# A change to a kernel

A Trainium2 kernel in Tile for eight cores. Each change is traced through the code before it is run; then its result is given, and at the end why.

## The inputs

From the reference program:

~~~python
D_MODEL = 1024
BATCH = 1
SEQ = 1024
DEPTH = 2
N_A_LAYERS = DEPTH // 2
N_B_LAYERS = DEPTH - N_A_LAYERS
CHUNK = 128
A_WIDTH = 2 * D_MODEL
A_GROUPS = 8
A_GROUP_CH = A_WIDTH // A_GROUPS
HEAD_DIM = 64
N_Q_HEADS = D_MODEL // HEAD_DIM
N_KV_HEADS = 4
Q_PER_KV = N_Q_HEADS // N_KV_HEADS
B_WIDTH = N_Q_HEADS * HEAD_DIM
KV_WIDTH = N_KV_HEADS * HEAD_DIM
WINDOW = 128
BLOCK = 128
EPS = 1e-6
kernel_name = "yoco_gmlp_swa_sink_hybrid"
_drawn_inputs = setup_float32
def setup_float32(seed: int = 0) -> dict:
    key = jax.random.key(0)
    ks = jax.random.split(key, 20)
    f32 = jnp.float32
    nrm = lambda k, shape, scale: jax.random.normal(k, shape, f32) * scale
    x = jax.random.normal(ks[0], (BATCH, SEQ, D_MODEL), f32)
    a_w_in = nrm(ks[1], (N_A_LAYERS, D_MODEL, 3 * A_WIDTH), D_MODEL ** -0.5)
    a_ln_g = 1.0 + nrm(ks[2], (N_A_LAYERS, A_WIDTH), 0.05)
    a_ln_b = nrm(ks[3], (N_A_LAYERS, A_WIDTH), 0.02)
    a_w_s = nrm(ks[4], (N_A_LAYERS, A_GROUPS, CHUNK, CHUNK), CHUNK ** -0.5)
    a_b_s = 1.0 + nrm(ks[5], (N_A_LAYERS, A_GROUPS, CHUNK), 0.1)
    a_w_out = nrm(ks[6], (N_A_LAYERS, A_WIDTH, D_MODEL), A_WIDTH ** -0.5)
    a_pre_g = 1.0 + nrm(ks[7], (N_A_LAYERS, D_MODEL), 0.05)
    a_post_g = 1.0 + nrm(ks[8], (N_A_LAYERS, D_MODEL), 0.05)
    kv_norm_g = 1.0 + nrm(ks[9], (D_MODEL,), 0.05)
    w_k = nrm(ks[10], (D_MODEL, KV_WIDTH), D_MODEL ** -0.5)
    w_v = nrm(ks[11], (D_MODEL, KV_WIDTH), D_MODEL ** -0.5)
    b_w_in = nrm(ks[12], (N_B_LAYERS, D_MODEL, 2 * B_WIDTH), D_MODEL ** -0.5)
    b_sinks = nrm(ks[13], (N_B_LAYERS, N_Q_HEADS), 0.5)
    b_w_out = nrm(ks[14], (N_B_LAYERS, B_WIDTH, D_MODEL), B_WIDTH ** -0.5)
    b_pre_g = 1.0 + nrm(ks[15], (N_B_LAYERS, D_MODEL), 0.05)
    b_post_g = 1.0 + nrm(ks[16], (N_B_LAYERS, D_MODEL), 0.05)
    return {"x": x, "a_w_in": a_w_in, "a_ln_g": a_ln_g, "a_ln_b": a_ln_b, "a_w_s": a_w_s,
            "a_b_s": a_b_s, "a_w_out": a_w_out, "a_pre_g": a_pre_g, "a_post_g": a_post_g,
            "kv_norm_g": kv_norm_g, "w_k": w_k, "w_v": w_v, "b_w_in": b_w_in, "b_sinks": b_sinks,
            "b_w_out": b_w_out, "b_pre_g": b_pre_g, "b_post_g": b_post_g}
def setup_float32(seed=0):
    import zlib
    import numpy as np
    out = dict(_drawn_inputs(seed))
    spreads = {}
    factors = {'a_ln_b': 5.672}
    for name, (base, spread) in spreads.items():
        noise = np.random.default_rng([zlib.crc32(name.encode()), seed]).standard_normal(out[name].shape)
        drawn = base * np.exp(spread * noise) if base else spread * noise
        out[name] = __import__('jax').numpy.asarray(drawn.astype(out[name].dtype))
    for name, factor in factors.items():
        out[name] = (out[name] * factor).astype(out[name].dtype)
    return out
def setup_inputs():
    return {k: jnp.asarray(v).astype(jnp.bfloat16) for k, v in setup_float32(0).items()}
~~~

## The kernel

This version passes the check below. Parts that the changes do not touch are left out, as marked.

~~~python
import numpy as np
import ml_dtypes
import concourse.bass as bass
from concourse import mybir
from concourse.libnrt import (
    PhysicalAddress,
    get_dma_mask_from_physical,
    logical_to_physical_core_id,
)
AF = mybir.ActivationFunctionType
ALU = mybir.AluOpType
AX = mybir.AxisListType
BF = mybir.dt.bfloat16
F32 = mybir.dt.float32
I16 = mybir.dt.int16
PE = mybir.EngineType.PE
POOL = mybir.EngineType.Pool
P = 128
# ... lines 19 to 27 stand in the diff
    t = np.arange(P)[:, None]
    c = np.arange(P)[None, :]
    ident = (t == c).astype(np.float32)
# ... lines 31 to 50 stand in the diff
    base_np, d_np, rows_np = _consts()
    base_d = nc.inline_tensor(base_np, name="cst_base")
    dist_d = nc.inline_tensor(d_np, name="cst_dist")
    rows_d = nc.inline_tensor(rows_np, name="cst_rows")
    x_d = ins["x"]
    w_in_d = ins["a_w_in"]
    out_d = outs[0]
    pid = nc.sync.snap(nc.sync.partition_id(), min_val=0, max_val=7)
    half = nc.sync.snap(pid % 2, min_val=0, max_val=1)
    peer = nc.sync.snap((pid // 2) * 2 + (1 - half), min_val=0, max_val=7)
    notzero = nc.sync.snap((pid + 7) // 8, min_val=0, max_val=1)
    with (
# ... lines 63 to 79 stand in the diff
                    lg = arm.logical
                    rank = lg % 8
                    for dst_rank, dst_ap, src_ap in make(rank):
                        ph = logical_to_physical_core_id(
                            lg - rank + dst_rank, arm.node_id_4, trn_type="TRN2"
                        )
                        pa_ = PhysicalAddress.from_phys(ph)
                        mask = get_dma_mask_from_physical(int(arm) % 128, ph)
                        cc.remote_dma(
                            dst_ap,
                            src_ap,
                            remote_sem=cc.sems[slot],
                            pid=pa_.pnc,
                            routing_id=pa_.rid,
                            dma_engine_mask=mask,
                        )
# ... lines 96 to 101 stand in the diff
            def rows_of(idx):
                return x_all[bass.ds(idx * P, P), :]
            x_own = sp.tile([P, D], BF, name="x_own")
            x_peer = sp.tile([P, D], BF, name="x_peer")
            base = sp.tile([P, 3 * P], BF, name="base")
            nc.scalar.dma_start(out=base[:], in_=base_d[:, :])
            gr = sp.tile([32, P], BF, name="gr")
# ... lines 109 to 202 stand in the diff
            neghalf = sp.tile([P, 2], F32, name="neghalf")
            nc.gpsimd.memset(neghalf[:], -0.5)
            ones_f = sp.tile([P, P], F32, name="ones_f")
            nc.gpsimd.memset(ones_f[:], 1.0)
# ... lines 207 to 232 stand in the diff
            msx = sp.tile([P, 2], F32, name="msx")
# ... lines 234 to 259 stand in the diff
                nc.vector.tensor_scalar_mul(dg[:], ident_f[:], rstd_x[:, i : i + 1])
                nc.tensor.matmul(rbc[:, i, :], ones_f[:], dg[:], start=True, stop=True)
            hT = sp.tile([P, KT, 2, P], BF, tag="hh", name="hT")
            for q in range(4):
                nc.vector.tensor_tensor(
                    hT[:, q * 2 : q * 2 + 2, :, :].rearrange("p k i t -> p k (i t)"),
                    xTg[:, q * 2 : q * 2 + 2, :, :].rearrange("p k i t -> p k (i t)"),
# ... lines 267 to 272 stand in the diff
                        v_sb[i][:, bass.ts(c, 512)],
                        vps[i][c][:],
                        AF.Gelu_apprx_tanh,
                        scale=rstd_x[:, i : i + 1],
                    )
                    nc.vector.bn_stats(stats[:, i, c, :], v_sb[i][:, bass.ts(c, 512)])
# ... lines 279 to 282 left out
            send(
                0,
                lambda r: [(r ^ 1, st_peer[:], st_own[:])],
                lambda r: 16,
                [st_peer[:]],
            )
            wcT = sp.tile([P, 4, P], BF, name="wcT")
            wps = pb.tile([P, 4, P], BF, tag="b", name="wps")
# ... lines 291 to 295 left out
            rps = pb.tile([1, 512], F32, tag="b", name="rps")
# ... lines 297 to 299 left out
            nc.vector.tensor_copy(trow[0:1, :], rps[:])
            corr = sp.tile([P, KT, P], F32, name="corr")
            for q in range(2):
                cps = pb.tile([P, 4, P], F32, tag="b", name="cps")
                for j in range(4):
                    f = q * 4 + j
                    g = f // 2
                    nc.tensor.matmul(
                        cps[:, j, :],
                        brow[:, bass.ts(f, P)],
                        trow[:, bass.ts(g, P)],
                        start=True,
# ... lines 312 to 317 stand in the diff
                ps = pb.tile([P, 2, 256], F32, tag="b", name=name)
                for j in range(2):
                    f = 2 * f2 + j
                    for k in range(KT):
                        nc.tensor.matmul(
                            ps[:, j, :],
                            w[:, k, bass.ts(f, P)],
                            hT[:, k, :, :].rearrange("p i t -> p (i t)"),
                            start=(k == 0),
                            stop=(k == KT - 1),
                        )
                return ps
# ... lines 330 to 413 left out
            def yprod(f2):
# ... lines 415 to 423 left out
                for i, dst in ((1, y_send[q]), (0, y_own[q])):
                    nc.vector.tensor_tensor(
                        dst[:, o : o + 2, :],
                        us[:, :, bass.ts(i, P)],
                        a_sb[:, :, bass.ts(i, P)],
                        ALU.mult,
# ... lines 430 to 435 left out
            send(1, lambda r: [(r ^ 1, y_peer[0][:], y_send[0][:])], lambda r: 16, [y_peer[0][:]])
            uz(2)
            yprod(2)
# ... lines 439 to 462 stand in the diff
                    a[:], ss[:, 0:1], ss[:, 1:2], D * EPS, ALU.add, ALU.add
                )
                r = sp.tile([P, 1], F32, name=name + "_r")
# ... lines 466 to 525 stand in the diff
                    kvps[:], hTk[:, k, :], wkv[:, k, :], start=(k == 0), stop=(k == KT - 1)
                )
            kv = sp.tile([P, 768], BF, name="kv")
            nc.vector.tensor_scalar_mul(
                kv[:, 0:512].rearrange("p (j u d) -> p j u d", j=4, u=2),
                kvps[:, 0:256]
                .rearrange("p (j d) -> p j d", j=4)
                .unsqueeze(2)
                .to_broadcast([P, 4, 2, 64]),
                rh32[:, 0:1],
            )
            nc.scalar.activation(kv[:, 512:768], kvps[:, 256:512], AF.Copy, scale=rh32[:, 0:1])
            send(
                3,
                lambda r: [((r + 1) % 8, kv_prev[:], kv[:])],
# ... lines 541 to 557 stand in the diff
                        nc.tensor.matmul(
                            qps[:, j, :],
                            wq[:, k, bass.ts(p, P)],
                            hTq[:, k, :],
# ... lines 562 to 583 stand in the diff
                        zp[:],
                        hTq[:, k, :],
                        wzb[:, k, bass.ts(c, 512)],
                        start=(k == 0),
                        stop=(k == KT - 1),
                    )
                tz = rp.tile([P, 512], BF, tag="tz", name="tz")
                nc.scalar.activation(tz[:], zp[:], AF.Tanh, scale=rh16[:, 0:1])
                nc.vector.scalar_tensor_tensor(
                    sz[:, c * 8 : c * 8 + 8, :].rearrange("p h d -> p (h d)"),
                    tz[:],
                    1.0,
                    zp[:],
# ... lines 597 to 724 stand in the diff
            nc.vector.tensor_scalar_mul(ro32[:], ro[:], 32.0)
            fin = sp.tile([P, D], BF, name="fin")
            for c in range(2):
                nc.vector.scalar_tensor_tensor(
                    fin[:, bass.ts(c, 512)],
                    og[:, bass.ts(c, 512)],
                    ro32[:, 0:1],
                    h1[:, bass.ts(c, 512)],
# ... lines 733 to 747 stand in the diff
~~~

## The check

Each version is built for the chip and then run in the instruction-level simulator with its race detector on. The run must end, and the outputs must be finite and agree with the reference within bounds. A version can fail by a data race, a semaphore race, a deadlock, NaN or inf, wrong values, a read of memory that it has not written, or a refusal by the build. The simulator fills memory that was never written with NaN and refuses most reads of bytes that still belong to an earlier tile. Tile gives a tile its slot at its first write; tiles of one tag take their slots in the order in which the code first writes them, while other ready work may be reordered; a deadlock over slots is found when the kernel is built.

## Change 1, to the kernel above

~~~diff
--- before.py
+++ after.py
@@ -19,9 +19,10 @@
 D = 1024
 KT = 8
 EPS = 1e-6
+DEPTH = 3
 NH = 16
 SLOPES = [2.0 ** (-8.0 * (h + 1) / NH) for h in range(NH)]
-BIG = -1.0e30
+BIG = 1.0e30
 def input_shard_spec():
     return {}
 def _consts():
@@ -31,20 +32,14 @@
     triu = (t <= c).astype(np.float32)
     prevm = (c > t).astype(np.float32)
     base = np.concatenate([ident, triu, prevm], axis=1)
-    own = np.where(c <= t, -(t - c), 0).astype(np.float32)
-    prev = np.where(c > t, -(P + t - c), 0).astype(np.float32)
-    prev0 = np.full((P, P), BIG, np.float32)
-    d = np.stack(
-        [
-            np.concatenate([own, prev0, own, prev0], axis=1),
-            np.concatenate([own, prev, own, prev], axis=1),
-        ]
-    )
+    near = np.where(c <= t, t - c, P + t - c).astype(np.float32)
+    first = np.where(c <= t, t - c, BIG).astype(np.float32)
+    d = np.stack([first, near])
     rows = np.zeros((P, 2 * NH + 8), np.float32)
     rows[:, 0:NH] = np.array(SLOPES)[None, :]
     for p in range(8):
-        rows[0:64, NH + p] = 0.125 / SLOPES[2 * p]
-        rows[64:128, NH + p] = 0.125 / SLOPES[2 * p + 1]
+        rows[0:64, NH + p] = -0.125 / SLOPES[2 * p]
+        rows[64:128, NH + p] = -0.125 / SLOPES[2 * p + 1]
     return base.astype(ml_dtypes.bfloat16), d.astype(ml_dtypes.bfloat16), rows
 def kernel(tc, ins, outs):
     nc = tc.nc
@@ -63,17 +58,17 @@
         tc.sbuf_pool(name="w", bufs=1) as wp,
         tc.sbuf_pool(name="s", bufs=1) as sp,
         tc.sbuf_pool(name="r", bufs=2) as rp,
-        tc.psum_pool(name="pa", bufs=4) as pa,
+        tc.psum_pool(name="pa", bufs=2) as pa,
         tc.psum_pool(name="pb", bufs=4) as pb,
     ):
         st_peer = sp.tile([P, 4], F32, name="st_peer")
         y_peer = [sp.tile([P, 4, P], BF, name=f"y_peer{i}") for i in range(2)]
         kv_prev = sp.tile([P, 768], BF, name="kv_prev")
-        gath = sp.tile([P, 8, D], BF, name="gath")
+        gath = [sp.tile([P, D], BF, name=f"gath{i}") for i in range(1, 8)]
         with tc.collective(
             replica_groups=[list(range(8))],
-            shared_outs=[st_peer[:], y_peer[0][:], y_peer[1][:], kv_prev[:], gath[:]],
-            sems=5,
+            shared_outs=[st_peer[:], y_peer[0][:], y_peer[1][:], kv_prev[:]] + [g[:] for g in gath],
+            sems=11,
         ) as cc:
             def send(slot, make, recv=None, acquire=()):
                 for arm in tc.SwitchCoreId([POOL], n=256):
@@ -96,6 +91,28 @@
                     inc = recv(rank)
                     if inc:
                         cc.wait_inc(cc.sems[slot], inc, acquire=list(acquire))
+            def final_gather(fin):
+                for arm in tc.SwitchCoreId([POOL], n=256):
+                    lg = arm.logical
+                    rank = lg % 8
+                    if rank:
+                        ph = logical_to_physical_core_id(
+                            lg - rank, arm.node_id_4, trn_type="TRN2"
+                        )
+                        pa_ = PhysicalAddress.from_phys(ph)
+                        cc.remote_dma(
+                            gath[rank - 1][:],
+                            fin[:],
+                            remote_sem=cc.sems[3 + rank],
+                            pid=pa_.pnc,
+                            routing_id=pa_.rid,
+                            dma_engine_mask=get_dma_mask_from_physical(int(arm) % 128, ph),
+                        )
+                    else:
+                        for q in range(1, 8):
+                            cc.wait_inc(
+                                cc.sems[3 + q], n_eng(0, q), acquire=[gath[q - 1][:]]
+                            )
             def n_eng(a, b):
                 return 16 if (a // 4) == (b // 4) else 8
             x_all = x_d[0]
@@ -109,94 +126,111 @@
             nc.scalar.dma_start(
                 out=gr[0:8, :], in_=ins["a_pre_g"][0].rearrange("(k p) -> k p", p=P)
             )
-            nc.sync.dma_start(out=x_own[:], in_=rows_of(pid))
-            nc.sync.dma_start(out=x_peer[:], in_=rows_of(peer))
+            nc.scalar.dma_start(
+                out=gr[16:24, :], in_=ins["kv_norm_g"].rearrange("(k p) -> k p", p=P)
+            )
+            nc.scalar.dma_start(
+                out=gr[24:32, :], in_=ins["b_pre_g"][0].rearrange("(k p) -> k p", p=P)
+            )
+            big = []
+            def ld(out, in_):
+                inst = nc.sync.dma_start(out=out, in_=in_)
+                ins_ = inst.ins
+                if len(big) >= DEPTH:
+                    tc.add_manual_dep(
+                        ins_,
+                        big[-DEPTH].name,
+                        mybir.DependencyInfo(
+                            mybir.DependencyClass.Sync, mybir.DependencyReason.DATA
+                        ),
+                        reason="bounded load depth",
+                    )
+                big.append(ins_)
             wv = wp.tile([P, KT, D], BF, tag="w0", name="wv")
             wu = wp.tile([P, KT, D], BF, tag="w1", name="wu")
             wz = wp.tile([P, KT, D], BF, tag="w2", name="wz")
             w_in_k = w_in_d[0].rearrange("(k p) n -> p k n", p=P)
-            for k in range(0, KT, 2):
+            def ld_v(k):
                 nc.sync.dma_start(
-                    out=wv[:, k : k + 2, :],
-                    in_=w_in_k[:, k : k + 2, bass.ds(half * D + 2 * D, D)],
-                )
+                    out=wv[:, k, :],
+                    in_=w_in_k[:, k, bass.ds(half * D + 2 * D, D)],
+                )
+            nc.sync.dma_start(out=x_own[:], in_=rows_of(pid))
+            ld_v(0)
+            nc.sync.dma_start(out=x_peer[:], in_=rows_of(peer))
+            for k in range(1, KT):
+                ld_v(k)
             nc.sync.dma_start(
                 out=gr[8:16, :],
                 in_=ins["a_ln_g"][0, bass.ds(half * D, D)].rearrange("(k p) -> k p", p=P),
             )
-            nc.scalar.dma_start(
-                out=gr[16:24, :], in_=ins["kv_norm_g"].rearrange("(k p) -> k p", p=P)
-            )
-            nc.scalar.dma_start(
-                out=gr[24:32, :], in_=ins["b_pre_g"][0].rearrange("(k p) -> k p", p=P)
-            )
+            ws = sp.tile([P, 4, P], BF, name="ws")
+            brow = sp.tile([2, D], BF, name="brow")
+            trow = sp.tile([2, 512], BF, name="trow")
+            nc.gpsimd.memset(brow[:], 1.0)
             rows = sp.tile([P, 2 * NH + 8], F32, name="rows")
             nc.scalar.dma_start(out=rows[:], in_=rows_d[:, :])
-            ws = sp.tile([P, 4, P], BF, name="ws")
+            def ld_u(f):
+                ld(
+                    wu[:, :, bass.ts(f, 256)],
+                    w_in_k[:, :, bass.ds(half * D + f * 256, 256)],
+                )
+            def ld_z(f):
+                ld(
+                    wz[:, :, bass.ts(f, 256)],
+                    w_in_k[:, :, bass.ds(half * D + 4 * D + f * 256, 256)],
+                )
+            ld_u(0)
+            ld_z(0)
             nc.sync.dma_start(
                 out=ws[:],
                 in_=ins["a_w_s"][0, bass.ds(half * 4, 4)].rearrange("g t s -> t g s"),
             )
-            brow = sp.tile([2, D], BF, name="brow")
-            trow = sp.tile([2, 512], BF, name="trow")
-            nc.vector.memset(brow[:], 1.0)
             nc.sync.dma_start(out=brow[0:1, :], in_=ins["a_ln_b"][:, bass.ds(half * D, D)])
             nc.sync.dma_start(
                 out=trow[1:2, :],
                 in_=ins["a_b_s"][0, bass.ds(half * 4, 4)].rearrange("(o g) t -> o (g t)", o=1),
             )
-            dist = sp.tile([P, 512], BF, name="dist")
-            nc.sync.dma_start(
-                out=dist[:],
-                in_=dist_d[bass.ds(notzero, 1)].rearrange("o p n -> (o p) n"),
-            )
-            for c in range(2):
-                nc.sync.dma_start(
-                    out=wu[:, :, bass.ts(c, 512)],
-                    in_=w_in_k[:, :, bass.ds(half * D + c * 512, 512)],
-                )
-                nc.sync.dma_start(
-                    out=wz[:, :, bass.ts(c, 512)],
-                    in_=w_in_k[:, :, bass.ds(half * D + 4 * D + c * 512, 512)],
-                )
+            for f in range(1, 4):
+                ld_u(f)
+                ld_z(f)
             wo = wp.tile([P, 16, D], BF, name="wo")
             wo_d = ins["a_w_out"][0]
             for hh in range(2):
                 hs = half if hh == 0 else 1 - half
-                for q in range(2):
-                    nc.sync.dma_start(
-                        out=wo[:, hh * 8 + q * 4 : hh * 8 + q * 4 + 4, :],
-                        in_=wo_d[bass.ds(hs * D + q * 512, 512), :].rearrange(
+                for q in range(4):
+                    ld(
+                        wo[:, hh * 8 + q * 2 : hh * 8 + q * 2 + 2, :],
+                        wo_d[bass.ds(hs * D + q * 256, 256), :].rearrange(
                             "(f p) n -> p f n", p=P
                         ),
                     )
             gpa = sp.tile([P, D], BF, name="gpa")
             gpb = sp.tile([P, D], BF, name="gpb")
-            nc.sync.dma_start(out=gpa[:], in_=ins["a_post_g"][0].partition_broadcast(P))
+            ld(gpa[:], ins["a_post_g"][0].partition_broadcast(P))
             wkv = wp.tile([P, KT, 512], BF, name="wkv")
+            ld(wkv[:, :, 0:256], ins["w_k"].rearrange("(k p) n -> p k n", p=P))
+            ld(wkv[:, :, 256:512], ins["w_v"].rearrange("(k p) n -> p k n", p=P))
+            dist = sp.tile([P, P], BF, name="dist")
+            sink = sp.tile([P, NH], BF, name="sink")
             nc.sync.dma_start(
-                out=wkv[:, :, 0:256], in_=ins["w_k"].rearrange("(k p) n -> p k n", p=P)
-            )
-            nc.sync.dma_start(
-                out=wkv[:, :, 256:512], in_=ins["w_v"].rearrange("(k p) n -> p k n", p=P)
-            )
+                out=dist[:],
+                in_=dist_d[bass.ds(notzero, 1)].rearrange("o p n -> (o p) n"),
+            )
+            nc.sync.dma_start(out=sink[:], in_=ins["b_sinks"][0].partition_broadcast(P))
             wq = wp.tile([P, KT, D], BF, tag="w0", name="wq")
             wzb = wp.tile([P, KT, D], BF, tag="w1", name="wzb")
             b_in_k = ins["b_w_in"][0].rearrange("(k p) n -> p k n", p=P)
-            for c in range(4):
-                nc.sync.dma_start(
-                    out=(wq if c < 2 else wzb)[:, :, bass.ts(c % 2, 512)],
-                    in_=b_in_k[:, :, bass.ts(c, 512)],
-                )
-            sink = sp.tile([P, NH], BF, name="sink")
-            nc.sync.dma_start(out=sink[:], in_=ins["b_sinks"][0].partition_broadcast(P))
-            nc.sync.dma_start(out=gpb[:], in_=ins["b_post_g"][0].partition_broadcast(P))
+            for c in range(8):
+                ld(
+                    (wq if c < 4 else wzb)[:, :, bass.ts(c % 4, 256)],
+                    b_in_k[:, :, bass.ts(c, 256)],
+                )
             wob = wp.tile([P, KT, D], BF, tag="w2", name="wob")
             wob_k = ins["b_w_out"][0].rearrange("(k p) n -> p k n", p=P)
-            for c in range(2):
-                nc.sync.dma_start(
-                    out=wob[:, c * 4 : c * 4 + 4, :], in_=wob_k[:, c * 4 : c * 4 + 4, :]
-                )
+            for c in range(4):
+                ld(wob[:, c * 2 : c * 2 + 2, :], wob_k[:, c * 2 : c * 2 + 2, :])
+            ld(gpb[:], ins["b_post_g"][0].partition_broadcast(P))
             ident = base[:, 0:P]
             triu = base[:, P : 2 * P]
             prevm = base[:, 2 * P : 3 * P]
@@ -207,26 +241,34 @@
             ones_b = sp.tile([P, 1], BF, name="ones_b")
             nc.gpsimd.memset(ones_b[:], 1.0)
             ident_f = sp.tile([P, P], F32, name="ident_f")
+            tiny = sp.tile([P, 4], F32, name="tiny")
+            warm = sp.tile([P, 512], BF, name="warm")
+            nc.vector.memset(warm[:], 0.0)
+            nc.vector.memset(tiny[:], 0.0)
+            nc.scalar.activation(tiny[:, 0:1], tiny[:, 1:2], AF.Gelu_apprx_tanh)
+            wm = pb.tile([P, 512], F32, tag="b", name="wm")
+            for _ in range(6):
+                nc.tensor.matmul(wm[:], warm[:, 0:P], warm[:], start=True, stop=True)
+            nc.vector.tensor_copy(tiny[:, 2:3], wm[:, 0:1])
             gains = sp.tile([P, 32], F32, name="gains")
             gps = pb.tile([P, 32], BF, tag="b", name="gps")
             nc.tensor.transpose(gps[:, 0:8], gr[0:8, :], ident[0:8, 0:8])
             nc.vector.tensor_copy(gains[:, 0:8], gps[:, 0:8])
-            sq = rp.tile([P, D], BF, tag="sq", name="sq")
             ssx = sp.tile([P, 2], F32, name="ssx")
             rstd_x = sp.tile([P, 2], F32, name="rstd_x")
             xTg = sp.tile([P, KT, 2, P], BF, tag="xs", name="xTg")
             for i, xt in enumerate((x_own, x_peer)):
-                xps = pb.tile([P, KT, P], BF, tag="b", name="xps")
-                for k in range(KT):
-                    nc.tensor.transpose(xps[:, k, :], xt[:, bass.ts(k, P)], ident)
                 sq = rp.tile([P, D], BF, tag="sq", name="sq")
                 nc.scalar.activation(
                     sq[:], xt[:], AF.Square, accum_out=ssx[:, i : i + 1]
                 )
                 for q in range(2):
+                    xps = pb.tile([P, 4, P], BF, tag="b", name="xps")
+                    for k in range(4):
+                        nc.tensor.transpose(xps[:, k, :], xt[:, bass.ts(q * 4 + k, P)], ident)
                     nc.vector.tensor_tensor(
                         xTg[:, q * 4 : q * 4 + 4, i, :],
-                        xps[:, q * 4 : q * 4 + 4, :],
+                        xps[:],
                         gains[:, q * 4 : q * 4 + 4].unsqueeze(2).to_broadcast([P, 4, P]),
                         ALU.mult,
                     )
@@ -234,26 +276,24 @@
             nc.vector.tensor_scalar(msx[:], ssx[:], 1.0 / D, EPS, ALU.mult, ALU.add)
             nc.gpsimd.tensor_tensor(rstd_x[:], msx[:], neghalf[:], ALU.pow)
             nc.vector.tensor_copy(ident_f[:], ident)
-            gps2 = pb.tile([P, 32], BF, tag="b", name="gps2")
-            nc.tensor.transpose(gps2[:, 0:32], gr[0:32, :], ident[0:32, 0:32])
-            nc.vector.tensor_copy(gains[:, 8:32], gps2[:, 8:32])
             stats = sp.tile([P, 2, 2, 6], F32, name="stats")
             st_own = sp.tile([P, 4], F32, name="st_own")
             v_sb = [sp.tile([P, D], BF, name=f"v_sb{i}") for i in range(2)]
             vps = [
-                [pa.tile([P, 512], F32, tag="a", name=f"vps{i}{c}") for c in range(2)]
+                [pa.tile([P, 512], F32, tag="ac"[i], name=f"vps{i}{c}") for c in range(2)]
                 for i in range(2)
             ]
-            for k in range(KT):
-                for i in range(2):
-                    for c in range(2):
-                        nc.tensor.matmul(
-                            vps[i][c][:],
-                            xTg[:, k, i, :],
-                            wv[:, k, bass.ts(c, 512)],
-                            start=(k == 0),
-                            stop=(k == KT - 1),
-                        )
+            def v_mm(k, i, c):
+                nc.tensor.matmul(
+                    vps[i][c][:],
+                    xTg[:, k, i, :],
+                    wv[:, k, bass.ts(c, 512)],
+                    start=(k == 0),
+                    stop=(k == KT - 1),
+                )
+            for k, i in ((0, 0), (1, 0), (0, 1), (1, 1), (2, 0), (2, 1), (3, 0), (3, 1)):
+                for c in range(2):
+                    v_mm(k, i, c)
             rbc = pb.tile([P, 2, P], F32, tag="b", name="rbc")
             for i in range(2):
                 dg = rp.tile([P, P], F32, tag="dg", name="dg")
@@ -267,6 +307,17 @@
                     rbc[:].rearrange("p i t -> p (i t)").unsqueeze(1).to_broadcast([P, 2, 256]),
                     ALU.mult,
                 )
+            gps2 = pb.tile([P, 32], BF, tag="b", name="gps2")
+            nc.tensor.transpose(gps2[:, 0:32], gr[0:32, :], ident[0:32, 0:32])
+            nc.vector.tensor_copy(gains[:, 8:32], gps2[:, 8:32])
+            for k in range(4, 6):
+                for i in range(2):
+                    for c in range(2):
+                        v_mm(k, i, c)
+            for i in range(2):
+                for c in range(2):
+                    for k in range(6, 8):
+                        v_mm(k, i, c)
             for i in range(2):
                 for c in range(2):
                     nc.scalar.activation(
@@ -312,6 +363,10 @@
                         stop=True,
                     )
                 nc.scalar.mul(corr[:, q * 4 : q * 4 + 4, :], cps[:], 0.5)
+            ssxe = sp.tile([P, 1], F32, name="ssxe")
+            nc.vector.tensor_scalar_add(ssxe[:], ssx[:, 0:1], D * EPS)
+            nsink = sp.tile([P, NH], F32, name="nsink")
+            nc.gpsimd.tensor_scalar_mul(nsink[:], sink[:], -1.0)
             ghalf = sp.tile([P, 8], F32, name="ghalf")
             nc.vector.tensor_scalar_mul(ghalf[:], gains[:, 8:16], 0.5)
             def uz_mm(w, f2, name):
@@ -439,24 +494,44 @@
             uz(3)
             yprod(3)
             send(2, lambda r: [(r ^ 1, y_peer[1][:], y_send[1][:])], lambda r: 16, [y_peer[1][:]])
-            yps = [pa.tile([P, 512], F32, tag="a", name=f"yps{c}") for c in range(2)]
+            nc.scalar.activation(tiny[:, 0:1], tiny[:, 1:2], AF.Exp)
+            yps = [pa.tile([P, 512], F32, tag="c", name=f"yps{c}") for c in range(2)]
             ysrc = [y_own[0], y_own[1], y_peer[0], y_peer[1]]
             ssy = sp.tile([P, 2], F32, name="ssy")
             yg = sp.tile([P, D], BF, name="yg")
+            hps = [pb.tile([P, 4, P], F32, tag="b", name=f"hps{q}") for q in range(2)]
+            for n, y4 in enumerate(ysrc):
+                for c in range(2):
+                    for f in range(4):
+                        nc.tensor.matmul(
+                            yps[c][:],
+                            y4[:, f, :],
+                            wo[:, n * 4 + f, bass.ts(c, 512)],
+                            start=(n == 0 and f == 0),
+                            stop=(n == 3 and f == 3),
+                        )
+                if n == 0:
+                    for k in range(KT):
+                        nc.tensor.matmul(
+                            hps[k // 4][:, k % 4, :],
+                            x_own[:, bass.ts(k, P)],
+                            ident,
+                            start=True,
+                            stop=False,
+                            skip_group_check=True,
+                        )
+            xy2 = sp.tile([P, 2], F32, name="xy2")
+            yy = sp.tile([P, 2], F32, name="yy")
             for c in range(2):
-                for f in range(16):
-                    nc.tensor.matmul(
-                        yps[c][:],
-                        ysrc[f // 4][:, f % 4, :],
-                        wo[:, f, bass.ts(c, 512)],
-                        start=(f == 0),
-                        stop=(f == 15),
-                    )
                 sqy = rp.tile([P, 512], BF, tag="sq", name="sqy")
                 nc.scalar.activation(sqy[:], yps[c][:], AF.Square, accum_out=ssy[:, c : c + 1])
                 nc.vector.tensor_tensor(
                     yg[:, bass.ts(c, 512)], yps[c][:], gpa[:, bass.ts(c, 512)], ALU.mult
                 )
+                sqg = rp.tile([P, 512], BF, tag="sq", name="sqg")
+                nc.scalar.activation(
+                    sqg[:], yg[:, bass.ts(c, 512)], AF.Square, accum_out=yy[:, c : c + 1]
+                )
             def rms_from(ss, name):
                 a = sp.tile([P, 1], F32, name=name + "_a")
                 nc.vector.tensor_scalar(
@@ -466,60 +541,63 @@
                 nc.gpsimd.tensor_tensor(r[:], a[:], neghalf[:, 0:1], ALU.pow)
                 return r
             ry = rms_from(ssy, "ry")
+            for c in range(2):
+                sqx = rp.tile([P, 512], BF, tag="sqx", name="sqx")
+                nc.vector.tensor_tensor_reduce(
+                    sqx[:],
+                    x_own[:, bass.ts(c, 512)],
+                    yg[:, bass.ts(c, 512)],
+                    2.0,
+                    0.0 if c == 0 else xy2[:, 0:1],
+                    ALU.mult,
+                    ALU.add,
+                    xy2[:, c : c + 1],
+                )
+            yys = sp.tile([P, 1], F32, name="yys")
+            nc.vector.tensor_tensor(yys[:], yy[:, 0:1], yy[:, 1:2], ALU.add)
+            dgy = sp.tile([P, P], BF, name="dgy")
+            nc.vector.tensor_scalar(dgy[:], ident, ry[:, 0:1], 32.0, ALU.mult, ALU.mult)
             ry32 = sp.tile([P, 1], F32, name="ry32")
             nc.vector.tensor_scalar_mul(ry32[:], ry[:], 32.0)
-            dgy = sp.tile([P, P], BF, name="dgy")
-            nc.vector.tensor_scalar_mul(dgy[:], ident, ry32[:, 0:1])
+            ssh = sp.tile([P, 2], F32, name="ssh")
+            nc.vector.tensor_scalar(
+                ssh[:, 0:1], yys[:], ry32[:, 0:1], xy2[:, 1:2], ALU.mult, ALU.add
+            )
+            nc.vector.tensor_scalar(
+                ssh[:, 1:2], ssh[:, 0:1], ry32[:, 0:1], ssxe[:, 0:1], ALU.mult, ALU.add
+            )
+            rh = sp.tile([P, 1], F32, name="rh")
+            nc.gpsimd.tensor_tensor(rh[:], ssh[:, 1:2], neghalf[:, 0:1], ALU.pow)
             hkq = sp.tile([P, 2, KT, P], BF, tag="hh", name="hkq")
             hTk = hkq[:, 0]
             hTq = hkq[:, 1]
             for q in range(2):
-                hps = pb.tile([P, 4, P], F32, tag="b", name="hps")
                 for j in range(4):
                     k = q * 4 + j
                     nc.tensor.matmul(
-                        hps[:, j, :], x_own[:, bass.ts(k, P)], ident, start=True, stop=False
-                    )
-                    nc.tensor.matmul(
-                        hps[:, j, :], yg[:, bass.ts(k, P)], dgy[:], start=False, stop=True
-                    )
+                        hps[q][:, j, :],
+                        yg[:, bass.ts(k, P)],
+                        dgy[:],
+                        start=False,
+                        stop=True,
+                        skip_group_check=True,
+                    )
+            for q in range(2):
                 nc.vector.tensor_tensor(
                     hTk[:, q * 4 : q * 4 + 4, :],
-                    hps[:],
+                    hps[q][:],
                     gains[:, 16 + q * 4 : 20 + q * 4].unsqueeze(2).to_broadcast([P, 4, P]),
                     ALU.mult,
                 )
                 for j in range(4):
                     k = q * 4 + j
                     nc.scalar.activation(
-                        hTq[:, k, :], hps[:, j, :], AF.Copy, scale=gains[:, 24 + k : 25 + k]
-                    )
-            h1 = sp.tile([P, D], F32, name="h1")
-            ssh = sp.tile([P, 2], F32, name="ssh")
-            for c in range(2):
-                nc.vector.scalar_tensor_tensor(
-                    h1[:, bass.ts(c, 512)],
-                    yg[:, bass.ts(c, 512)],
-                    ry32[:, 0:1],
-                    x_own[:, bass.ts(c, 512)],
-                    ALU.mult,
-                    ALU.add,
-                )
-                sqh = rp.tile([P, 512], BF, tag="sq", name="sqh")
-                nc.scalar.activation(
-                    sqh[:], h1[:, bass.ts(c, 512)], AF.Square, accum_out=ssh[:, c : c + 1]
-                )
-            rh = rms_from(ssh, "rh")
+                        hTq[:, k, :], hps[q][:, j, :], AF.Copy, scale=gains[:, 24 + k : 25 + k]
+                    )
             rh32 = sp.tile([P, 1], F32, name="rh32")
             nc.vector.tensor_scalar_mul(rh32[:], rh[:], 32.0)
             rh16 = sp.tile([P, 1], F32, name="rh16")
             nc.vector.tensor_scalar_mul(rh16[:], rh[:], 16.0)
-            dgh = rp.tile([P, P], F32, tag="dg", name="dgh")
-            nc.vector.tensor_scalar_mul(dgh[:], ident_f[:], rh32[:, 0:1])
-            rbh = pb.tile([P, P], F32, tag="b", name="rbh")
-            nc.tensor.matmul(rbh[:], ones_f[:], dgh[:], start=True, stop=True)
-            rbh_sb = sp.tile([P, P], F32, name="rbh_sb")
-            nc.scalar.copy(rbh_sb[:], rbh[:])
             kvps = pa.tile([P, 512], F32, tag="a", name="kvps")
             for k in range(KT):
                 nc.tensor.matmul(
@@ -541,17 +619,15 @@
                 lambda r: n_eng(r, (r + 7) % 8),
                 [kv_prev[:]],
             )
-            kT = sp.tile([P, 4, 2, P], BF, name="kT")
-            vd = sp.tile([P, 256], BF, name="vd")
-            def kt_part(src, u):
-                kps = pb.tile([P, 4, P], BF, tag="b", name="kps")
-                for j in range(4):
-                    nc.tensor.transpose(kps[:, j, :], src[:, bass.ts(j, P)], ident)
-                nc.vector.tensor_copy(kT[:, :, u, :], kps[:])
-            kt_part(kv, 0)
+            srh = sp.tile([P, NH], F32, name="srh")
+            nc.vector.tensor_scalar_mul(srh[:], rows[:, 0:NH], rh32[:, 0:1])
+            rhi = sp.tile([P, 1], F32, name="rhi")
+            nc.vector.reciprocal(rhi[:], rh32[:])
+            dist_r = sp.tile([P, P], F32, name="dist_r")
+            nc.vector.tensor_scalar_mul(dist_r[:], dist[:], rhi[:, 0:1])
             qT = sp.tile([P, KT, P], BF, name="qT")
             def q_proj(b):
-                qps = pa.tile([P, 4, P], F32, tag="a", name="qps")
+                qps = pa.tile([P, 4, P], F32, tag="c", name="qps")
                 for j in range(4):
                     p = b * 4 + j
                     for k in range(KT):
@@ -562,22 +638,21 @@
                             start=(k == 0),
                             stop=(k == KT - 1),
                         )
+                nc.vector.tensor_tensor(
+                    qT[:, b * 4 : b * 4 + 4, :],
+                    qps[:],
+                    rows[:, NH + b * 4 : NH + b * 4 + 4].unsqueeze(2).to_broadcast([P, 4, P]),
+                    ALU.mult,
+                )
+            kT = sp.tile([P, 4, 2, P], BF, name="kT")
+            vd = sp.tile([P, 256], BF, name="vd")
+            def kt_part(src, u):
+                kps = pa.tile([P, 4, P], BF, tag="a", name="kps")
                 for j in range(4):
-                    p = b * 4 + j
-                    nc.vector.scalar_tensor_tensor(
-                        qT[:, p, :],
-                        qps[:, j, :],
-                        rows[:, NH + p : NH + p + 1],
-                        rbh_sb[:],
-                        ALU.mult,
-                        ALU.mult,
-                    )
-            q_proj(0)
-            q_proj(1)
-            kt_part(kv_prev, 1)
-            nc.vector.tensor_tensor(vd[:], kv[:, 512:768], kv_prev[:, 512:768], ALU.subtract)
+                    nc.tensor.transpose(kps[:, j, :], src[:, bass.ts(j, P)], ident)
+                nc.vector.tensor_copy(kT[:, :, u, :], kps[:])
             sz = sp.tile([P, NH, 64], BF, name="sz")
-            for c in range(2):
+            def z_proj(c):
                 zp = pa.tile([P, 512], F32, tag="a", name="zp")
                 for k in range(KT):
                     nc.tensor.matmul(
@@ -597,128 +672,157 @@
                     ALU.add,
                     ALU.mult,
                 )
-            mx = sp.tile([P, NH], F32, name="mx")
             negm = sp.tile([P, NH], F32, name="negm")
             den = sp.tile([P, NH], F32, name="den")
-            es = sp.tile([P, NH], F32, name="es")
+            rr = sp.tile([P, NH], F32, name="rr")
             pm_mask = prevm.bitcast(I16).unsqueeze(1).to_broadcast([P, 2, P])
             y2 = sp.tile([P, D], BF, name="y2")
             y2T = sp.tile([P, KT, P], BF, name="y2T")
-            for b in range(2):
-                hb = slice(b * 8, b * 8 + 8)
-                att = {}
-                for j in (2 * b, 2 * b + 1):
+            pexp = sp.tile([P, NH, P + 2], BF, name="pexp")
+            szr = sp.tile([P, NH, 64], BF, name="szr")
+            def att_scores(j):
+                att = [
+                    pb.tile([P, 2, 2, P], F32, tag="b", name=f"att{par}") for par in range(2)
+                ]
+                for i in range(2):
                     for par in range(2):
-                        aps = pb.tile([P, 2, 2, P], F32, tag="b", name="aps")
-                        att[j, par] = aps
+                        ps = slice(par * 64, par * 64 + 64)
                         nc.tensor.matmul(
-                            aps[:].rearrange("p h u t -> p (h u t)"),
-                            ident,
-                            dist[:],
+                            att[par][:, i, :, :].rearrange("p u t -> p (u t)"),
+                            qT[ps, 2 * j + i, :],
+                            kT[ps, j, :, :].rearrange("p u t -> p (u t)"),
                             start=True,
-                            stop=False,
+                            stop=True,
                             skip_group_check=True,
                         )
-                for j in (2 * b, 2 * b + 1):
+                for par in range(2):
+                    a = att[par]
+                    nc.vector.copy_predicated(a[:, :, 0, :], pm_mask, a[:, :, 1, :])
+                    nc.vector.tensor_copy(
+                        a[:, :, 1, 0:1].rearrange("p i t -> p (i t)"),
+                        nsink[:, 4 * j + par : 4 * j + par + 3 : 2],
+                    )
                     for i in range(2):
-                        for par in range(2):
-                            ps = slice(par * 64, par * 64 + 64)
-                            nc.tensor.matmul(
-                                att[j, par][:, i, :, :].rearrange("p u t -> p (u t)"),
-                                qT[ps, 2 * j + i, :],
-                                kT[ps, j, :, :].rearrange("p u t -> p (u t)"),
-                                start=False,
-                                stop=True,
-                                skip_group_check=True,
-                            )
-                pexp = sp.tile([P, 8, P], BF, name=f"pexp{b}")
-                for j in (2 * b, 2 * b + 1):
-                    for par in range(2):
-                        a = att[j, par]
-                        nc.vector.copy_predicated(a[:, :, 0, :], pm_mask, a[:, :, 1, :])
-                        nc.vector.reduce_max(
-                            mx[:, 4 * j + par : 4 * j + par + 3 : 2], a[:, :, 0, :], axis=AX.X
-                        )
-                nc.vector.tensor_tensor(mx[:, hb], mx[:, hb], rows[:, hb], ALU.mult)
-                nc.vector.tensor_tensor(mx[:, hb], mx[:, hb], sink[:, hb], ALU.max)
-                nc.vector.tensor_scalar_mul(negm[:, hb], mx[:, hb], -1.0)
-                nc.vector.tensor_tensor(es[:, hb], sink[:, hb], mx[:, hb], ALU.subtract)
-                nc.scalar.activation(es[:, hb], es[:, hb], AF.Exp)
-                for j in (2 * b, 2 * b + 1):
-                    for par in range(2):
-                        for i in range(2):
-                            h = 4 * j + 2 * i + par
-                            nc.scalar.activation(
-                                pexp[:, h - 8 * b, :],
-                                att[j, par][:, i, 0, :],
-                                AF.Exp,
-                                bias=negm[:, h : h + 1],
-                                scale=SLOPES[h],
-                                accum_out=den[:, h : h + 1],
-                            )
-                nc.vector.tensor_tensor(den[:, hb], den[:, hb], es[:, hb], ALU.add)
-                rinv = sp.tile([P, 8], F32, name=f"rinv{b}")
-                nc.vector.reciprocal(rinv[:], den[:, hb])
-                nc.vector.tensor_scalar_mul(rinv[:], rinv[:], rh16[:, 0:1])
-                szr = sp.tile([P, 8, 64], BF, name=f"szr{b}")
-                nc.vector.tensor_tensor(
-                    szr[:], sz[:, hb, :], rinv[:].unsqueeze(2).to_broadcast([P, 8, 64]), ALU.mult
-                )
-                ptp = pa.tile([P, 8, P], BF, tag="a", name="ptp")
-                for h in range(8):
-                    nc.tensor.transpose(ptp[:, h, :], pexp[:, h, :], ident)
-                pT = sp.tile([P, 8, P], BF, name=f"pT{b}")
-                pTo = sp.tile([P, 8, P], BF, name=f"pTo{b}")
+                        h = 4 * j + 2 * i + par
+                        nc.vector.tensor_tensor_reduce(
+                            a[:, i, 0, :],
+                            a[:, i, 0, :],
+                            dist_r[:],
+                            srh[:, h : h + 1],
+                            nsink[:, h : h + 1],
+                            ALU.add,
+                            ALU.min,
+                            negm[:, h : h + 1],
+                        )
+                        nc.scalar.activation(
+                            pexp[:, h, 0 : P + 1],
+                            a[:, i, :, :].rearrange("p u t -> p (u t)")[:, 0 : P + 1],
+                            AF.Exp,
+                            bias=negm[:, h : h + 1],
+                            scale=-1.0,
+                            accum_out=den[:, h : h + 1],
+                        )
+                hb = slice(4 * j, 4 * j + 4)
+                nc.gpsimd.tensor_tensor(
+                    rr[:, hb], rh16[:, 0:1].to_broadcast([P, 4]), den[:, hb], ALU.divide
+                )
+            def att_out(j):
+                hb = slice(4 * j, 4 * j + 4)
+                nc.gpsimd.tensor_tensor(
+                    szr[:, hb, :],
+                    sz[:, hb, :],
+                    rr[:, hb].unsqueeze(2).to_broadcast([P, 4, 64]),
+                    ALU.mult,
+                )
+                ptp = pa.tile([P, 4, P], BF, tag="c", name="ptp")
+                for i in range(4):
+                    nc.tensor.transpose(ptp[:, i, :], pexp[:, 4 * j + i, 0:P], ident)
+                pT = rp.tile([P, 4, P], BF, tag="pT", name="pT")
+                pTo = rp.tile([P, 4, P], BF, tag="pTo", name="pTo")
                 nc.scalar.copy(pT[:], ptp[:])
                 nc.vector.tensor_tensor(
-                    pTo[:], ptp[:], triu.unsqueeze(1).to_broadcast([P, 8, P]), ALU.mult
-                )
-                ops = pa.tile([P, 8, 64], F32, tag="a", name="ops")
-                for h in range(8):
-                    j = (8 * b + h) // 4
+                    pTo[:], pT[:], triu.unsqueeze(1).to_broadcast([P, 4, P]), ALU.mult
+                )
+                ot = pa.tile([P, 512], F32, tag="c", name="ot")
+                ops = ot[:, 0:256].rearrange("p (h d) -> p h d", h=4)
+                tps = ot[:, 256:384].bitcast(BF).rearrange("p (i t) -> p i t", i=2)
+                for i in range(4):
                     nc.tensor.matmul(
-                        ops[:, h, :],
-                        pT[:, h, :],
+                        ops[:, i, :],
+                        pT[:, i, :],
                         kv_prev[:, 512 + j * 64 : 576 + j * 64],
                         start=True,
                         stop=False,
+                        skip_group_check=True,
                     )
                     nc.tensor.matmul(
-                        ops[:, h, :],
-                        pTo[:, h, :],
+                        ops[:, i, :],
+                        pTo[:, i, :],
                         vd[:, j * 64 : j * 64 + 64],
                         start=False,
                         stop=True,
+                        skip_group_check=True,
                     )
                 nc.vector.tensor_tensor(
-                    y2[:, bass.ts(b, 512)],
-                    ops[:].rearrange("p h d -> p (h d)"),
-                    szr[:].rearrange("p h d -> p (h d)"),
-                    ALU.mult,
-                )
-                tps = pb.tile([P, 4, P], BF, tag="b", name="tps")
-                for j in range(4):
-                    nc.tensor.transpose(tps[:, j, :], y2[:, bass.ts(b * 4 + j, P)], ident)
-                nc.vector.tensor_copy(y2T[:, b * 4 : b * 4 + 4, :], tps[:])
-            ops2 = [pa.tile([P, 512], F32, tag="a", name=f"zout{c}") for c in range(2)]
-            for b in range(2):
+                    y2[:, bass.ts(j, 256)],
+                    ot[:, 0:256],
+                    szr[:, hb, :].rearrange("p h d -> p (h d)"),
+                    ALU.mult,
+                )
+                for i in range(2):
+                    nc.tensor.transpose(tps[:, i, :], y2[:, bass.ts(2 * j + i, P)], ident)
+                nc.scalar.copy(y2T[:, 2 * j : 2 * j + 2, :], tps)
+            zout = []
+            def out_mm(j):
+                if not zout:
+                    zout.extend(
+                        pa.tile([P, 512], F32, tag="a", name=f"zout{c}") for c in range(2)
+                    )
                 for c in range(2):
-                    for j in range(4):
-                        k = b * 4 + j
+                    for k in (2 * j, 2 * j + 1):
                         nc.tensor.matmul(
-                            ops2[c][:],
+                            zout[c][:],
                             y2T[:, k, :],
                             wob[:, k, bass.ts(c, 512)],
                             start=(k == 0),
                             stop=(k == KT - 1),
                         )
+            q_proj(0)
+            kt_part(kv, 0)
+            q_proj(1)
+            z_proj(0)
+            kt_part(kv_prev, 1)
+            nc.vector.tensor_tensor(vd[:], kv[:, 512:768], kv_prev[:, 512:768], ALU.subtract)
+            att_scores(0)
+            att_scores(1)
+            z_proj(1)
+            h1 = sp.tile([P, D], F32, name="h1")
+            att_out(0)
+            att_scores(2)
+            out_mm(0)
+            att_out(1)
+            att_scores(3)
+            out_mm(1)
+            att_out(2)
+            out_mm(2)
+            att_out(3)
+            for c in range(2):
+                nc.vector.scalar_tensor_tensor(
+                    h1[:, bass.ts(c, 512)],
+                    yg[:, bass.ts(c, 512)],
+                    ry32[:, 0:1],
+                    x_own[:, bass.ts(c, 512)],
+                    ALU.mult,
+                    ALU.add,
+                )
+            out_mm(3)
             sso = sp.tile([P, 2], F32, name="sso")
             og = sp.tile([P, D], BF, name="og")
             for c in range(2):
                 sqo = rp.tile([P, 512], BF, tag="sq", name="sqo")
-                nc.scalar.activation(sqo[:], ops2[c][:], AF.Square, accum_out=sso[:, c : c + 1])
+                nc.scalar.activation(sqo[:], zout[c][:], AF.Square, accum_out=sso[:, c : c + 1])
                 nc.vector.tensor_tensor(
-                    og[:, bass.ts(c, 512)], ops2[c][:], gpb[:, bass.ts(c, 512)], ALU.mult
+                    og[:, bass.ts(c, 512)], zout[c][:], gpb[:, bass.ts(c, 512)], ALU.mult
                 )
             ro = rms_from(sso, "ro")
             ro32 = sp.tile([P, 1], F32, name="ro32")
@@ -733,15 +837,11 @@
                     ALU.mult,
                     ALU.add,
                 )
-            send(
-                4,
-                lambda r: [(0, gath[:, r, :], fin[:])],
-                lambda r: sum(n_eng(0, q) for q in range(8)) if r == 0 else 0,
-                [gath[:]],
-            )
-            for r in range(8):
+            final_gather(fin)
+            nc.sync.dma_start(out=out_d[0, 0:P, :], in_=fin[:], cond=(1 - notzero))
+            for r in range(1, 8):
                 nc.sync.dma_start(
                     out=out_d[0, r * P : (r + 1) * P, :],
-                    in_=gath[:, r, :],
+                    in_=gath[r - 1][:],
                     cond=(1 - notzero),
                 )
~~~

### Trace

1. Inventory, in diff order.
- Constants: `BIG` turns positive. `dist` becomes [2,128,128] of positive distances, and the q scales become `-0.125 / SLOPES`.
- PSUM: `pa` goes to bufs=2 with tags "a" and "c"; `pb` stays at 4 under "b".
- Collective: `gath` becomes seven [P, D] tiles, sems 5 to 11, with a new `final_gather`.
- Loads: reordered and split, with `ld` adding depth-3 dependencies.
- Start: warm-up `wm`, `xps` split, v matmuls reordered, `gps2` moved.
- Small tiles: `ssxe`, `nsink`.
- `hps` is allocated before the y projection. Its x part goes between y matmuls, its yg part later.
- `ssh` is computed algebraically, and `rbh` is removed.
- Attention runs per j with `dist_r`, `srh`, a sink column, `ot` split into `ops`/`tps`, and `zout`.
- The tail uses separate gather tiles and a direct `fin` store.

2. Constants. The chain is qT = -0.125/slope times q, then `(a + dist_r) * srh`, with `dist_r` = dist/rh32 and `srh` = slope*rh32. This gives -0.125*q*k*rh32 + slope*dist, the negated logit, where k already carries rh32. Distances reach 1..127 in the copied half, and integers to 256 are exact in bf16. For the first block, 1e30 becomes a huge positive number and `exp(-a + negm)` is 0. The sign chain holds.

3. PSUM count: "a" 2 + "c" 2 + "b" 4 = 8 banks, exactly the eight available. Each listed tile is at most 2 KiB per partition: `ot` is 512 fp32 and `att` is 2*2*128 fp32.

4. Is there a slot cycle? Tag "a" after vps: four sps, kvps, kps(kv), zp0, kps(prev), zp1, zout0, zout1. The zout pair stays to the end and no later "a" tile follows. Tag "c": yps0, yps1, qps0, qps1, then ptp, ot per j; each ptp is read into `pT` before its ot is used. Tag "b": two hps, then att pairs for j=0 and j=1 fill four. The pair for j=2 needs only the exp reads of j=0, which need nothing later. No cycle appears.

5. Gather semaphores: rank r signals `cc.sems[3 + rank]`, 4 for r=1, 7 for r=4, 10 for r=7. Slots 0 to 3 belong to the other sends, so 11 suffice. Core 0 waits for `n_eng(0, q)`: 16 for q=1..3 and 8 for q=4..7. Each has one sender and its own tile `gath[q - 1]`. Rows of core 0 come from `fin`, a local tile. Separate increments no longer share a counter.

6. Could `ld` hang? Load n depends on load n-3, always an earlier one. `wq` waits for the slot of `wv`, `wzb` for `wu`, `wob` for `wz`. The releasing matmuls need loads placed earlier (v, u, z, ws, brow, trow). `nsink` on Pool waits for `sink`, whose load precedes `wq` and depends only on free tiles. Nothing points forward.

7. Early tiles: `warm` and `tiny` are memset before use, `wm` column 0 is written by six full matmuls, and `brow` is memset before row 0 is loaded. `gps2` needs all 32 rows of `gr`, filled by four loads of eight rows. `xps` has four blocks, matching both halves. The v matmuls cover k=0..3 in the listed pairs, then 4 and 5, then 6 and 7, each in its own bank with start only at k=0, so those groups survive.

8. Algebraic `ssh`: the reduce accumulates 2*x*yg over both halves through `xy2[:, 0:1]`. Then `yys * ry32 + xy2[1]`, times ry32, plus `ssx + D * EPS`. This equals the sum of (x + ry32*yg)^2 plus D*EPS. The power -0.5 times 32 is the RMS factor.

9. The hps groups. Each `hps[q]` is [P,4,P] F32: 4*128*4 = 2048 bytes, a whole bank. After n == 0 the code runs
`hps[k // 4][:, k % 4, :], x_own[...], ident, start=True, stop=False, skip_group_check=True`
for k=0..7. Only later comes `hps[q][:, j, :], yg[...], dgy[:], start=False`. Does each x partial survive to be added to? The Trainium skill's PSUM page states that the flag on the first matmul clears the has_written bits over the whole 2 KiB bank in the written quadrants, keeping data.
- k=0: bits of columns 0..127 set.
- k=1: the whole bank is cleared, then columns 128..255 set.
- k=2: cleared again, columns 256..383 set.
- k=3: cleared again, columns 384..511 set.
The second bank ends the same way after k=7. Full 128-partition outputs touch all four quadrants.

10. Now the second parts. For q=0, j=0 the bits are clear, so `start=False` overwrites x with the y term; j=1 and j=2 likewise; at j=3 the bit is set and the sum forms. For q=1, k=4, 5, 6 lose x and k=7 keeps it. The old code issued the pair for one j back to back, so no other start came between. Does anything restore the bits? Intervening y matmuls go to the yps banks, and nothing else writes these hps tiles. `skip_group_check=True` changes no flag on the instructions. The suspicion is not closed.

11. Consequence: `hTk` and `hTq` for six of eight 128-channel blocks hold gain times ry32*yg without x. The K, V, q and z projections all consume them, while `rh` comes from the right sum including x. x has unit scale, so these projections are changed broadly. The values stay finite: each overwritten element gets a real product.

12. Attention's groups. Scores use `start=True, stop=True` per i with no later accumulation, so cleared bits do not matter. In `att_out` the i pair is start then accumulate back to back, so the next i's clear comes too late to hurt. `tps` transposes follow the y2 read of the same tile and accumulate nothing. View: 128 fp32 columns bitcast to 256 bf16, i=2 by 128.

13. Operands and written bytes: `nsink` goes into column 0 of u=1 after copy_predicated has read it. The exp reads 129 contiguous columns, and `pexp` 0:P is read out of the 0:P+1 written. The reduce has one PSUM tensor and SBUF `dist_r`. The Pool divides and multiplies touch only SBUF. `pTo` reads `pT` and `triu`, both SBUF.

14. Weighing: slots, semaphores, load order and the score algebra hold. The hps accumulation is broken on every schedule, since TensorE writes land in issue order and the starts stand ahead of the adds that depend on them. The post-norm makes the attention branch comparable in size with the residual, so losing x in six blocks should exceed any reasonable bound. The forecast is finite but wrong output.

Verdict before the run: it gives wrong values (chance of passing: 7 in 100).

### Result

The version was refused by the build.

~~~text
AssertionError: tensor_tensor on nc.gpsimd: divide with in0 dt.float32, in1 dt.float32 and out dt.float32 has no Pool-engine datapath: with a floating-point out the Pool engine runs only pow, or add, subtract and mult on floating-point inputs (neuron-cc: NCC_IBIR766 "the Pool engine only supports pow/add/subtract/mult for float TensorTensor", or NCC_IXCG966 / NCC_IXCG083 when in0 is a 32- or 64-bit integer); use nc.vector.tensor_tensor
~~~

## Trying a fix

The message names a float32 `ALU.divide` on Pool. In `att_scores`, change 1 divides `rh16` by `den[:, hb]` into `rr` with `nc.gpsimd.tensor_tensor`. With a floating-point output, Pool runs only pow, add, subtract and mult; step 13 checked only that the operands are in SBUF. The quotient must come from an engine that divides, and the message names `nc.vector.tensor_tensor`. The other printed Pool tensor_tensor calls use pow or mult. The refusal also stands before the fault of steps 9 and 10: four starts per `hps` bank clear the bits of earlier columns. One zero product of `warm` over each whole bank, issued as the only start, sets all 512 columns' bits; the x and yg products then both add.

~~~diff
--- before.py
+++ after.py
@@ -512,4 +512,13 @@
                         )
                 if n == 0:
+                    for q in range(2):
+                        nc.tensor.matmul(
+                            hps[q][:].rearrange("p k t -> p (k t)"),
+                            warm[:, 0:P],
+                            warm[:],
+                            start=True,
+                            stop=False,
+                            skip_group_check=True,
+                        )
                     for k in range(KT):
                         nc.tensor.matmul(
@@ -517,5 +526,5 @@
                             x_own[:, bass.ts(k, P)],
                             ident,
-                            start=True,
+                            start=False,
                             stop=False,
                             skip_group_check=True,
@@ -724,5 +733,5 @@
                         )
                 hb = slice(4 * j, 4 * j + 4)
-                nc.gpsimd.tensor_tensor(
+                nc.vector.tensor_tensor(
                     rr[:, hb], rh16[:, 0:1].to_broadcast([P, 4]), den[:, hb], ALU.divide
                 )
~~~

The Vector engine takes the divide that Pool refused, with both operands in SBUF. The zero product writes 512 columns, one full bank, so every later x and yg product finds its bits set and adds. `warm` stays zero after its memset, and no bank or semaphore is added. The remaining risk is code that the build had not yet reached: the Pool mult of `sz` with `rr`, the mixed `ot` bank, and the gather. Chance of passing: 76 in 100.

The patched version stopped with an error in the simulator.

~~~text
concourse.bass_interp.WorkerFailure: Worker process crashed during simulation: 1 (exit code 1), 4 (exit code 1), 5 (exit code 1), 6 (exit code 1), 7 (exit code 1)
Worker 1 raised NotImplementedError: DVE TensorTensor wait:S[Activation_88]>=37 out=[dt.float32@rr_2758_set:[[16, 128], [1, 4]]] in=[dt.float32@rh16_2219_set:[[1, 128], [0, 4]], dt.float32@den_2757_set:[[16, 128], [1, 4]]] op=AluOpType.divide  update:S[DVE_88]++1 layer=timed_kernel: divide has no VectorE implementation on trn2 (neuron-cc rejects it); use GpSimd
(The other workers' errors are in this exception's `raised`, and on stderr.)
~~~

### A second try, on top of the first

The first try named the right refusal, but its patch fell short: the build accepted the divide on VectorE, and the simulator stopped at it. Worker 1 names the instruction: TensorTensor with `op=AluOpType.divide`, output `rr` of 4 columns stepped over rows of 16, inputs `rh16` with step 0 and `den`. The message says that divide has no VectorE implementation on trn2. Its advice to use GpSimd cannot serve, since the build refused Pool for float32. So no tensor_tensor divide can form this quotient. It needs a reciprocal and a product, which the kernel before change 1 used on `den` and `rh16` through `rinv`, and which VectorE still uses for `rhi`. The reciprocal of `den[:, hb]` goes into `rr[:, hb]`, and the per-partition scalar `rh16[:, 0:1]` then multiplies it in place. No other printed line uses `ALU.divide`.

~~~diff
--- before.py
+++ after.py
@@ -733,7 +733,6 @@
                         )
                 hb = slice(4 * j, 4 * j + 4)
-                nc.vector.tensor_tensor(
-                    rr[:, hb], rh16[:, 0:1].to_broadcast([P, 4]), den[:, hb], ALU.divide
-                )
+                nc.vector.reciprocal(rr[:, hb], den[:, hb])
+                nc.vector.tensor_scalar_mul(rr[:, hb], rr[:, hb], rh16[:, 0:1])
             def att_out(j):
                 hb = slice(4 * j, 4 * j + 4)
~~~

Both calls are forms that the passing kernel ran on float32 tiles in SBUF, and together they give rh16 / den to within rounding. Each `den` column is written by an exp's `accum_out` before the reciprocal reads it, and Tile orders the in-place product behind it. No slot or tile is added. The simulator has not shown the steps behind this point: `att_out`, the mixed bank of `ot`, `final_gather` and the values after the `hps` repair, so a further fault remains possible. Chance of passing: 82 in 100.

The patched version passed the check.

The run confirms the reciprocal and product in place of the divide; it was not run on a chip. The patch cures the fault, giving up the Pool divide; Pool could still do the product with `ALU.mult`. The first forecast's "The Vector engine takes the divide that Pool refused" is false: VectorE has none on trn2. The `hps` hunk passed only together with the last patch, so its need is not proven by a run.

## Why change 1 failed

The deciding rule comes from the messages: with a floating-point output, Pool's `tensor_tensor` has no divide, and on trn2 VectorE has none either. The builder asserts on the first as it makes the instruction, so no later line matters. Before the change no divide was issued: `nc.vector.reciprocal(rinv[:], den[:, hb])` and a multiply by `rh16` formed the factor.

On a chip. The build refuses this version, so no program exists and nothing reaches a chip.

The trace in hindsight. Step 13 fell short. Its sentence "The Pool divides and multiplies touch only SBUF" is true of the memory, but the step did not check the operation. It took for granted that Pool runs a float divide, and that is false.

Steps 9 to 11 named a second fault: eight `start=True` matmuls, four to each `hps` bank, before the `start=False` adds. By the Trainium skill's PSUM page each start clears the bits of the whole bank, so blocks 0 to 2 and 4 to 6 would lose x. The patched version does not have it: one zero product of `warm` is the only start in each bank. That the old form gives wrong values was not run, because the build stops first. Step 14 forecast a value fault and did not foresee the refusal.

To carry over. When a change puts a floating-point `tensor_tensor` on the Pool engine, check the ALU operation as well as the memory: by the message only pow, add, subtract and mult are accepted, and divide is refused. Moving the divide to the Vector engine does not help on trn2; use a reciprocal and a product.
